# A change to a kernel

A Trainium2 kernel in raw Bass. Each change is traced through the code before it is run; then its result is given, and at the end why.

## The inputs

From the reference program:

~~~python
D_MODEL = 1024
BATCH = 1
SEQ = 256
DEPTH = 2
CHUNK = 64
N_MIXERS = 2
MIX_WIDTH = D_MODEL // 2
SGU_CHUNK = 128
SGU_HEADS = 4
SGU_HEAD_DIM = MIX_WIDTH // SGU_HEADS
CONV_WIDTH = 3
N_MEM = 256
XA_HEADS = 4
XA_HEAD_DIM = MIX_WIDTH // XA_HEADS
N_EXPERTS = 16
N_GROUPS = 4
GROUP_SIZE = N_EXPERTS // N_GROUPS
TOP_K = 2
D_EXPERT = D_MODEL // 2
N_A = (DEPTH + 1) // 2
N_B = DEPTH // 2
ALPHA = (2 * DEPTH) ** 0.25
BETA = (8 * DEPTH) ** -0.25
LN_EPS = 1e-5
H_A = 8
NOPE = 64
ROPE_D = 32
V_A = 64
Q_LORA = 256
KV_LORA = 128
W_A = H_A * V_A
H_B = 8
HD_B = 64
W_B = H_B * HD_B
H_C = 8
HD_C = 64
W_C = H_C * HD_C
DECAY_LORA = 64
AAA_LORA = 64
MV_LORA = 32
SHIFT_COLS = 3 * W_C + DECAY_LORA + AAA_LORA
ROPE_THETA = 10000.0
Q_BLOCK = 128
RWKV_DECAY_SCALE = 0.606531
GN_EPS = 64e-5
EPS = 1e-6
NEG_INF = -1e30
IN_SIZES = (Q_LORA, KV_LORA, ROPE_D, W_A,
            W_B, W_B, W_B, H_B, W_B,
            SHIFT_COLS, W_C,
            3 * D_MODEL)
IN_COLS = sum(IN_SIZES)
def setup_inputs(seed=0):
    out = dict(first_inputs(seed))
    for name, value in second_inputs(seed + 1).items():
        if name != "x":
            out[name + "_2"] = value
    return out
def setup_inputs(seed=0):
    import zlib
    import numpy as np
    out = dict(_drawn_inputs(seed))
    spreads = {}
    factors = {'sgu_ln_g': 3.352,
     'sgu_b': 2.82,
     'mla_qa_g_2': 8.0,
     'mla_kva_g_2': 8.0,
     'mla_q_g_2': 8.0,
     'mla_knope_g_2': 8.0,
     'mla_krope_g_2': 8.0,
     'fox_q_g_2': 8.0,
     'fox_k_g_2': 8.0,
     'rwkv_k_k_2': 4.502,
     'rwkv_lnx_g_2': 6.327,
     'rwkv_lnx_b_2': 6.379}
    for name, (base, spread) in spreads.items():
        noise = np.random.default_rng([zlib.crc32(name.encode()), seed]).standard_normal(out[name].shape)
        drawn = base * np.exp(spread * noise) if base else spread * noise
        out[name] = __import__('jax').numpy.asarray(drawn.astype(out[name].dtype))
    for name, factor in factors.items():
        out[name] = (out[name] * factor).astype(out[name].dtype)
    return out
~~~

## The kernel

This version passes the check below. Parts that the changes do not touch are left out, as marked.

~~~python
import concourse.bass as bass
from concourse import mybir
from contextlib import ExitStack
P = 128
T = 256
TT = T // P
D = 1024
KD = D // P
MIX = 512
KM = MIX // P
NHX = 4
XSCALE = P ** -0.5
NE, NG, GS = 16, 4, 4
F = 512
# ... lines 15 to 23 left out
CH = 64
DECAY = -0.606531
SLOT = 4096
# ... lines 27 to 32 stand in the diff
RAW = 4
UNITS = 2 * NE * PER_EXPERT
USIGS = UNITS + SPLITS
LSIGS = UNITS + RAW
GROUP_SLOTS = (("gate", 0), ("up", 0), ("gate", 1), ("up", 1), ("down", 0), ("gate", 2), ("up", 2), ("down", 1),
               ("gate", 3), ("up", 3), ("down", 2), ("down", 3))
# ... lines 39 to 51 left out
PIECE_AT = {}
# ... lines 53 to 66 left out
C_ID, C_STRICT, C_INCL, C_BLOCK, C_TRI, C_ONES, C_LEV = [P * n for n in range(7)]
# ... lines 68 to 80 left out
R_SGUG, R_SGUB, R_SGUBIAS, R_RB = 0, MIX, 2 * MIX, 3 * MIX
NROWA = R_RB + NE
# ... lines 83 to 88 left out
def two_blocks(nc, x0, x0T, memT0, sguT, wfirst0, wfirst1, wmoe, wsecond, lora, rw, consts, colp, rowa, lnrows, rows2, out):
# ... lines 90 to 94 left out
    MUL, ADD, SUB, MAX, MIN = ALU.mult, ALU.add, ALU.subtract, ALU.max, ALU.min
    ctx = ExitStack()
    with ctx:
# ... lines 98 to 100 left out
        def sem(name):
            if name not in semaphores:
                semaphores[name] = ctx.enter_context(nc.semaphore(name))
            return semaphores[name]
        def v3(ap, a):
            return ap.rearrange("p (a b) -> p a b", a=a)
# ... lines 107 to 122 left out
        x_nat = v3(sb("x_nat", TT * D), TT)
# ... lines 124 to 126 left out
        xT_hi = reduced("xT_hi", wide_at + 4 * TT * D, KD, T)
        xT_lo = reduced("xT_lo", low_at, KD, T)
# ... lines 129 to 132 left out
        rwt_hi = reduced("rwt_hi", rows_at + 4 * 2 * D, KD, NE)
        rwt_lo = reduced("rwt_lo", rwt_at, KD, NE)
# ... lines 135 to 138 left out
        small = sb("small", 640)
# ... lines 140 to 142 left out
        banks = [ctx.enter_context(nc.psum_tensor(f"bank{b}", [P, 512], f32)) for b in range(8)]
# ... lines 144 to 160 left out
        def mat(c):
            return cst[:, c:c + P]
        def mat4(c):
            return bc(mat(c).unsqueeze(1), P, 4, P)
        ident = mat(C_ID)
        def per_channel(ap, n):
            return bc(ap.unsqueeze(2), P, ap.shape[1], n)
        def per_column(ap, n):
            return bc(ap.unsqueeze(1), P, n, ap.shape[1])
        S_BN, S_MV, S_VAR, S_RSTD = small[:, 0:24], small[:, 24:28], small[:, 28:60], small[:, 60:92]
        S_MX, S_NM, S_SUM, S_RS = small[:, 92:108], small[:, 108:124], small[:, 124:140], small[:, 140:156]
        S_SC, S_SEL, S_COMB = small[:, 160:192], small[:, 192:224], small[:, 224:256]
        S_GSC, S_GRANK, S_RANK = small[:, 256:264], small[:, 264:272], small[:, 272:304]
# ... lines 174 to 179 stand in the diff
        c1 = Carve()
        memT_hi = reduced("memT_hi", arena_at, KD, T)
        c1.at += KD * T
        rowa_sb = c1(NROWA)
# ... lines 184 to 199 left out
        xg = ce(NG, KD, P)
        og_at = ce.at
        og_spill = ce(D)
        og = ce(NG, D)
        og_flat = arena[:, og_at:ce.at]
        pick = ce(TT, NG, P)
        put = ce(TT, NG, P)
        put_spill = ce(TT, P)
        sg, hh = ce(F), ce(F)
        pick_r = reduced("pick_r", arena_at + 4 * ce.at, TT, NG * P)
        ce.at += TT * NG * P
        x_hi = [reduced(f"x_hi{tt}", arena_at + 4 * (og_at + D + tt * D), D) for tt in range(TT)]
        x_lo = [reduced(f"x_lo{tt}", arena_at + 4 * (og_at + 3 * D + tt * D), D) for tt in range(TT)]
# ... lines 213 to 220 left out
        now_hi = [reduced(f"now_hi{b}", arena_at + 4 * now_at[b], KD, P) for b in range(2)]
        now_lo = [reduced(f"now_lo{b}", arena_at + 4 * (now_at[b] + KD * P), KD, P) for b in range(2)]
# ... lines 223 to 284 left out
        bank_full = [sem(f"bank_full{b}") for b in range(8)]
        bank_free = [sem(f"bank_free{b}") for b in range(8)]
        dve_step, act_step = sem("dve_step"), sem("act_step")
# ... lines 288 to 291 left out
            def next(self, name):
                self.seen[name] = self.seen.get(name, 0) + 1
                return self.seen[name]
            def sends(self, s):
                first = 1 if s in bank_free else 0
                self.sent[s.name] = self.sent.get(s.name, first) + 1
                self.last, self.value = s, self.sent[s.name]
                return 1
# ... lines 300 to 306 left out
            def reuse(self, b):
                self.uses[b] += 1
                return self.uses[b]
            def used(self, b):
                return self.uses[b] + 1
# ... lines 312 to 316 left out
        per_body = GS * PER_EXPERT
        @block.sync
        def _(sp):
# ... lines 320 to 329 left out
            for i in range(DEPTH):
# ... lines 331 to 338 left out
                with sp.Fori(0, NG // 2) as j:
                    for s in range(4 * per_body):
                        sp.wait_ge(sem("lo_ready"), j * (4 * per_body) + (LSIGS * i + s + 1))
                        r, half = s % RAW, s % 2
                        sp.dma_start(ring[:, r * HALF_SLOT:(r + 1) * HALF_SLOT],
                                     wmoe[i, j, s // 2, :, half * HALF_SLOT:(half + 1) * HALF_SLOT]).then_inc(sem(f"raw_full{r}"), 16)
                sp.wait_ge(sem("split_free"), USIGS * (i + 1))
# ... lines 346 to 363 left out
        def _(pool):
# ... lines 365 to 367 left out
            pool.dma_start(rowa_sb, rowa[0, :].partition_broadcast(P)).then_inc(sem("par_loaded"), 16)
            pool.dma_start(col, colp).then_inc(sem("par_loaded"), 16)
            pool.dma_start(rwt, rw).then_inc(sem("par_loaded"), 16)
            for n in range(2 * DEPTH):
                if n:
                    pool.wait_ge(sem("x_ready"), n)
                pool.dma_start(rows[:, 0:2 * D], lnrows[n, :].partition_broadcast(P)).then_inc(sem("rows_loaded"), 16)
                if n % 2 == 0:
                    i = n // 2
                    pool.wait_ge(sem("h_ready"), HSIGS * i + 1)
# ... lines 378 to 383 stand in the diff
                        nc.gpsimd.tensor_tensor(now_lo[g % 2], xg[:, g, :, :], now_hi[g % 2], SUB).then_inc(sem("tokens_ready"), 1)
            for l in range(DEPTH):
# ... lines 386 to 389 left out
                pool.dma_start(norm_row, rows2[l, 0:D].partition_broadcast(P)).then_inc(sem("norm_loaded"), 16)
                pool.wait_ge(sem("x_ready"), 2 * DEPTH + l)
                pool.dma_start(rows[:, D:NROWS], rows2[l, D:NROWS].partition_broadcast(P)).then_inc(sem("rows_loaded"), 16)
                pool.dma_start(lora_sb, lora[l, :, :]).then_inc(sem("lora_loaded"), 16)
        @block.tensor
        def _(pe_eng):
            pe = TensorCounts()
            def mark(ins, full):
                if full is not None:
                    ins.then_inc(bank_full[full], 1)
                elif pe.pending:
                    pe.pending -= 1
                    ins.then_inc(sem("piece_free"), 1)
            def mm(o, lhsT, rhs, start=True, stop=True, full=None, loose=False):
                mark(nc.tensor.matmul(o, lhsT, rhs, start=start, stop=stop, skip_group_check=loose), full)
            def tr(o, i, full=None):
                mark(nc.tensor.transpose(o, i, ident), full)
# ... lines 407 to 421 left out
            def transpose_tokens(src, first, second):
                for g in range(4):
                    tt, half = g // 2, g % 2
# ... lines 425 to 436 left out
            def three(o, x, w, first, last, full=None):
                mm(o, x[0], w[0], start=first, stop=False)
                mm(o, x[0], w[1], start=False, stop=False)
                mm(o, x[1], w[0], start=False, stop=last, full=full)
            def three_T(o, w, x, first, last, full=None):
                mm(o, w[0], x[0], start=first, stop=False)
                mm(o, w[0], x[1], start=False, stop=False)
                mm(o, w[1], x[0], start=False, stop=last, full=full)
            def proj_T(name, rhsT, bs, tiles=4):
                for part in range(-(-tiles // 2)):
# ... lines 447 to 451 left out
                    for m in range(n):
                        for k in range(KD):
                            end = k == KD - 1 and m == n - 1
# ... lines 455 to 457 left out
            def proj(name, lT, bs, n=512):
                for part in range(2):
                    hi, lo = piece(name, part)
                    hi, lo = v3(hi, 4), v3(lo, 4)
                    for tt in range(TT):
# ... lines 463 to 465 left out
                        for k in range(4):
                            end = part == 1 and k == 3
                            at, tok = 4 * part + k, slice(tt * P, (tt + 1) * P)
                            three(banks[b][:, 0:n], (lT[0][:, at, tok], lT[1][:, at, tok]), (hi[:, k, :], lo[:, k, :]),
                                  at == 0, end, full=b if end else None)
            def proj_whole(name, lT, bs, kt, part=0):
                for at in range(0, kt, 4):
                    w = v3(piece(name, part + at // 4), 4)
                    for tt in range(TT):
# ... lines 475 to 477 left out
                        for k in range(4):
                            end = at + k == kt - 1
# ... lines 480 to 482 left out
            for i in range(DEPTH):
# ... lines 484 to 544 left out
                for n in range(2):
                    proj_whole((f"wo{i}a", f"wo{i}b")[n], catT, (n, 2 + n), KD)
                if i + 1 < DEPTH:
                    proj("kvv1", memT, (7, 5))
                pe.close()
                transpose_tokens(x_nat, "x_first", "x_ready")
# ... lines 551 to 592 stand in the diff
                    def unit():
                        u = place[0]
                        place[0] += 1
                        pe_eng.wait_ge(sem("lo_ready"), j * (4 * per_body) + (LSIGS * i + RAW + 2 * per_body * par + u + 1))
                        return w_hi[u % SPLITS], w_lo[u % SPLITS]
                    def free_before(ins):
                        if place[0] > 1:
                            ins.then_inc(sem("split_free"), 1)
# ... lines 601 to 614 left out
                    def gate(e):
                        if e == 0:
                            pe_eng.wait_ge(sem("tokens_ready"), j * 2 + (TSIGS * i + par + 1))
                        pe_eng.wait_ge(sem("silu_done"), one + e)
                        hidden(banks[5]).then_inc(sem("gate_full"), 1)
                    def up(e):
                        pe_eng.wait_ge(sem("h_ready"), one + e)
                        hidden(banks[4]).then_inc(sem("up_full"), 1)
                    def turn(e):
                        pe_eng.wait_ge(sem("h_ready"), one + (e + 1))
                        for k in range(KM):
                            ins = nc.tensor.transpose(banks[6][:, k * P:(k + 1) * P], hh[:, k * P:(k + 1) * P], ident)
                        ins.then_inc(sem("hT_full"), 1)
                    def down(e, half):
                        if half == 0:
                            pe_eng.wait_ge(sem("hT_ready"), j * (2 * GS) + (NE * i + GS * par + e + 1))
                            if e == 0:
                                pe_eng.wait_ge(sem("og_ready"), j * 4 + (GSIGS * i + 2 * par + 2))
                        whi, wlo = unit()
                        for n in range(2):
                            for k in range(KM // 2):
                                cols = slice(k * D + n * 512, k * D + (n + 1) * 512)
                                kt = KM // 2 * half + k
                                a, ins = split_three(banks[(7, 3)[n]][:, :], hT_hi[e % 2], hT_lo[e % 2], kt, whi[:, cols], wlo[:, cols],
                                               e == 0 and kt == 0, e == GS - 1 and kt == KM - 1)
                                if n == 0 and k == 0:
# ... lines 641 to 658 stand in the diff
                        w = slot_ready(GROUP_SLOTS.index(("gate", e)), KD)
                        if e == 0:
                            pe_eng.wait_ge(sem(kind + "tokens_ready"), 1)
                        pe_eng.wait_ge(sem(kind + "silu_done"), one + e)
                        for k in range(KD):
                            ins = nc.tensor.matmul(banks[5][:, :], spill_now[:, k, :], w[:, k, :], start=k == 0, stop=k == KD - 1)
                            if e == 1 and k == 0:
                                ins.then_inc(sem(kind + "ring_free"), 1)
                        ins.then_inc(sem(kind + "gate_full"), 1)
                    def up(e):
                        w = slot_ready(GROUP_SLOTS.index(("up", e)), KD)
                        pe_eng.wait_ge(sem(kind + "h_ready"), one + e)
                        for k in range(KD):
                            ins = nc.tensor.matmul(banks[4][:, :], spill_now[:, k, :], w[:, k, :], start=k == 0, stop=k == KD - 1)
                            if e == 0 and k == 0:
                                ins.then_inc(sem(kind + "ring_free"), 1)
                        ins.then_inc(sem(kind + "up_full"), 1)
                    def turn(e):
                        pe_eng.wait_ge(sem(kind + "h_ready"), one + (e + 1))
                        for k in range(KM):
                            ins = nc.tensor.transpose(banks[6][:, k * P:(k + 1) * P], hh[:, k * P:(k + 1) * P], ident)
                            if e < GS - 1 and k == 0:
                                ins.then_inc(sem(kind + "ring_free"), 1)
                        ins.then_inc(sem(kind + "hT_full"), 1)
                    def down(e, n):
                        if n == 0:
                            down.w = slot_ready(GROUP_SLOTS.index(("down", e)), KM)
                            pe_eng.wait_ge(sem(kind + "hT_ready"), e + 1)
                        for k in range(KM):
                            ins = nc.tensor.matmul(banks[(7, 3)[n]][:, :], hT_spill[:, e % 2, k, :], down.w[:, k, n * 512:(n + 1) * 512],
                                                   start=e == 0 and k == 0, stop=e == GS - 1 and k == KM - 1)
                            if n == 0 and k == 0 and e < GS - 1:
                                ins.then_inc(sem(kind + "ring_free"), 1)
                        if n == 1:
                            ins.then_inc(sem(kind + "ring_free"), 1)
                        elif e == GS - 1:
                            ins.then_inc(sem(kind + "down_full"), 1)
                    gate(0)
                    up(0)
                    for e in range(1, GS):
                        gate(e)
                        turn(e - 1)
                        up(e)
                        down(e - 1, 0)
                        if e == GS - 1:
                            turn(e)
# ... lines 705 to 715 stand in the diff
                    for k in range(KD):
                        for tt in range(TT):
                            nc.tensor.matmul(banks[4 + k // 4][:, (k % 4) * P:(k % 4 + 1) * P], x_nat[:, tt, k * P:(k + 1) * P],
                                             pick[:, tt, 0, :], start=tt == 0, stop=tt == 1)
                    for tt in range(TT):
                        nc.tensor.matmul(banks[6][:, 0:GS], pick[:, tt, 0, :], S_C4[:, tt * GS:(tt + 1) * GS], start=tt == 0, stop=tt == 1)
                    for tt in range(TT):
                        ins = nc.tensor.transpose(banks[7][:, tt * P:(tt + 1) * P], pick[:, tt, 0, :], ident)
                    ins.then_inc(sem(kind + "gathered"), 1)
                    def spill_slot(s, kt):
                        pe_eng.wait_ge(sem(f"spill{i}_ring_full{s % 2}"), 16 * (s // 2 + 1))
                        return v3(spill_w[s % 2], kt)
# ... lines 728 to 745 stand in the diff
                    for g in range(4):
                        tt, hg = g // 2, g % 2
# ... lines 748 to 1016 left out
        def _(act_eng):
            act = Counts()
            act.shifts = 0
            def copy_out(o, b, bank_ap, func=ACT.Copy):
                act_eng.wait_ge(bank_full[b], act.next(("full", b)))
                nc.scalar.activation(o, bank_ap, func).then_inc(bank_free[b], act.sends(bank_free[b]))
# ... lines 1023 to 1025 left out
            def turned_x():
                for g in range(4):
                    tt, half = g // 2, g % 2
# ... lines 1029 to 1032 left out
            def high_to(name, more=2):
                end = min(PIECE_AT[name] + more, last_piece)
# ... lines 1035 to 1049 left out
            for i in range(DEPTH):
# ... lines 1051 to 1062 left out
                soon, later = (("u", "sv"), ("bg", "cg"))[i]
# ... lines 1064 to 1089 left out
                else:
# ... lines 1091 to 1097 left out
                    nc.scalar.activation(S_MARK[:, 0:1], cgT[:, 3, 0:1], ACT.Copy).then_inc(sem("gelu_done"), act.sends(sem("gelu_done")))
# ... lines 1099 to 1103 left out
                roots(2)
                if i + 1 < DEPTH:
# ... lines 1106 to 1126 stand in the diff
                    def high(u):
                        r = u % RAW
                        act_eng.wait_ge(sem(f"raw_full{r}"), j * (16 * per_body) + 16 * (UNITS // RAW * i + 2 * per_body // RAW * par + u // RAW + 1))
                        act_eng.wait_ge(sem("split_free"), units + (u + 1))
                        nc.scalar.activation(w_hi[u % SPLITS], ring[:, r * HALF_SLOT:(r + 1) * HALF_SLOT],
                                             ACT.Copy).then_inc(sem("hi_ready"), 1)
                    def silu(e):
                        act_eng.wait_ge(sem("gate_full"), before + (e + 1))
                        act_eng.wait_ge(sem("h_ready"), before + (i + 1 + e))
                        nc.scalar.activation(sg, banks[5][:, :], ACT.Silu).then_inc(sem("silu_done"), 1)
                    def turned(e):
# ... lines 1138 to 1151 stand in the diff
                nc.scalar.activation(og_flat[:, NG * D:NG * D + 512], banks[7][:, :], ACT.Copy).then_inc(sem("og_ready"), 1)
                act_eng.wait_ge(sem("spill_known"), i + 1)
                spilt = act_eng.value_load(spill_info[0:1, 0:1], min_val=0, max_val=NG)
                def spill_gates(kind, sums):
                    for e in range(GS):
                        act_eng.wait_ge(sem(kind + "gate_full"), e + 1)
                        act_eng.wait_ge(sem(kind + "h_ready"), e + 1)
                        nc.scalar.activation(sg, banks[5][:, :], ACT.Silu).then_inc(sem(kind + "silu_done"), 1)
                        if e:
                            act_eng.wait_ge(sem(kind + "hT_full"), e)
                            nc.scalar.activation(hT_spill[:, (e - 1) % 2, :, :], v3(banks[6][:, :], KM), ACT.Copy).then_inc(sem(kind + "hT_ready"), 1)
# ... lines 1163 to 1172 left out
                    nc.scalar.activation(S_MARK[:, 2:3], S_SC[:, 0:1], ACT.Silu).then_inc(sem(kind + "silu_done"), 1)
# ... lines 1174 to 1300 left out
        def _(dve_eng):
# ... lines 1302 to 1305 left out
            def copy_out(o, b, bank_ap):
                dve_eng.wait_ge(bank_full[b], dve.next(("full", b)))
                v.tensor_copy(o, bank_ap).then_inc(bank_free[b], dve.sends(bank_free[b]))
# ... lines 1309 to 1354 left out
            for i in range(DEPTH):
# ... lines 1356 to 1369 left out
                soon, later = (("u", "sv"), ("bg", "cg"))[i]
# ... lines 1371 to 1430 left out
                for n in range(2):
                    for tt in range(TT):
                        b = n + 2 * tt
                        dve_eng.wait_ge(bank_full[b], dve.next(("full", b)))
                        v.scalar_tensor_tensor(y_nat[:, tt, n * 512:(n + 1) * 512], x_nat[:, tt, n * 512:(n + 1) * 512], ALPHA,
                                                        banks[b][:, :], MUL, ADD).then_inc(bank_free[b], dve.sends(bank_free[b]))
                        if n:
                            tile_stats(y_nat, tt)
# ... lines 1439 to 1448 stand in the diff
                v.tensor_tensor(pairs[:, :, 3:5], sel4[:, :, 2:4], bc(sel4[:, :, 1:2], P, TT * NG, 2), ADD).then_inc(dve_step, dve.sends(dve_step))
                v.tensor_tensor(pairs[:, :, 5:6], sel4[:, :, 3:4], sel4[:, :, 2:3], ADD).then_inc(dve_step, dve.sends(dve_step))
# ... lines 1451 to 1453 left out
                def ranks(vals, a, dst):
# ... lines 1455 to 1461 left out
                    v.tensor_tensor(v3(eq, a), v3(eq, a), per_column(cst[:, C_TIE:C_TIE + GS * GS], a), MUL).then_inc(dve_step, dve.sends(dve_step))
# ... lines 1463 to 1466 left out
                    dve_eng.wait_ge(dve.last, dve.value)
                ranks(v3(S_GSC, TT), TT, S_GRANK)
# ... lines 1469 to 1477 stand in the diff
                dve_eng.wait_ge(dve.last, dve.value)
                chosen = pick_r.rearrange("p a (g t) -> p (a g) t", g=NG)
                v.tensor_tensor(chosen, per_column(cst[:, C_IOTA:C_IOTA + P], TT * NG), per_channel(S_KEY, P),
                                ALU.is_equal).then_inc(sem("slots_ready"), dve.sends(sem("slots_ready")))
                v.tensor_tensor(pick.rearrange("p a g t -> p (a g) t"), per_column(cst[:, C_IOTA:C_IOTA + P], TT * NG), per_channel(S_KEY, P),
# ... lines 1483 to 1485 left out
                v.tensor_tensor(S_COMB, S_SC, S_RANK, MUL).then_inc(dve_step, dve.sends(dve_step))
# ... lines 1487 to 1489 left out
                v.tensor_reduce(S_RS[:, 0:TT], v3(S_C4, TT), AX, ADD).then_inc(dve_step, dve.sends(dve_step))
# ... lines 1491 to 1493 left out
                v.tensor_tensor(v3(S_C4, TT), v3(S_C4, TT), per_channel(S_RS[:, 0:TT], GS), MUL).then_inc(sem("comb_ready"), dve.sends(sem("comb_ready")))
# ... lines 1495 to 1497 left out
                dve_eng.wait_ge(dve.last, dve.value)
                v.tensor_copy(spill_info[:, 0:1], S_CNT[:, 0:1]).then_inc(dve_step, dve.sends(dve_step))
# ... lines 1500 to 1513 stand in the diff
                    def low(u):
                        r = u % RAW
                        dve_eng.wait_ge(sem("hi_ready"), units + (u + 1))
                        v.tensor_tensor(w_lo[u % SPLITS], ring[:, r * HALF_SLOT:(r + 1) * HALF_SLOT],
                                        w_hi[u % SPLITS], SUB).then_inc(sem("lo_ready"), 1)
# ... lines 1519 to 1533 stand in the diff
                        low(u)
                def spill_sums(kind, sums):
                    for e in range(GS):
                        dve_eng.wait_ge(sem(kind + "up_full"), e + 1)
                        dve_eng.wait_ge(sem(kind + "silu_done"), e + 2)
# ... lines 1539 to 1545 stand in the diff
                v.tensor_copy(og_flat[:, NG * D + 512:(NG + 1) * D], banks[3][:, :]).then_inc(sem("og_ready"), 1)
                dve_eng.wait_ge(sem("spill_known"), i + 1)
                spilt = dve_eng.value_load(spill_info[0:1, 0:1], min_val=0, max_val=NG)
                with dve_eng.If(spilt > 0):
                    kind = f"spill{i}_"
                    v.tensor_reduce(S_KMAX, v3(S_KEY, TT), AX, MAX).then_inc(sem(kind + "places"), 1)
# ... lines 1552 to 1554 left out
                    v.tensor_copy(S_BIG[:, 0:1], S_KEY[:, 0:1]).then_inc(sem(kind + "h_ready"), 1)
                    dve_eng.wait_ge(sem(kind + "copied"), 3)
                    spill_sums(kind, og_spill[:, 512:D])
                for b in range(4):
                    half = slice((b % 2) * 512, (b % 2 + 1) * 512)
# ... lines 1560 to 1599 left out
            def shift(l, first, tiles, dcol=dcol):
# ... lines 1601 to 1603 left out
                for m in range(tiles):
                    mu = 12 + l * CP_LAYER + first + m
                    ins = v.scalar_tensor_tensor(sh[:, first + m, :], dcol[:, m, :], col[:, mu:mu + 1], pcol[:, m, 1:T + 1], MUL, ADD)
# ... lines 1607 to 1637 left out
            def merge_half(n):
                half = slice(n * 512, (n + 1) * 512)
# ... lines 1640 to 1645 left out
            def gated_y(tt):
                tok = slice(tt * P, (tt + 1) * P)
                dve_eng.wait_ge(bank_full[0], dve.next(("full", 0)))
                v.tensor_tensor(oT_c[:, :, tok], v3(banks[0][:, :], 4), gates[:, 0, :, tok], MUL).then_inc(bank_free[0], dve.sends(bank_free[0]))
            def merge(first):
                dve_eng.wait_ge(sem("sgm_ready"), dve.next("sgm_ready"))
                for n in range(2):
                    for tt in range(TT):
                        b = n + 2 * tt
                        dve_eng.wait_ge(bank_full[b], dve.next(("full", b)))
                        half = slice(n * 512, (n + 1) * 512)
# ... lines 1657 to 1661 left out
            for l in range(DEPTH):
# ... lines 1663 to 1670 left out
                for tt in range(TT):
                    ins = v.scalar_tensor_tensor(y_nat[:, tt, :], x_nat[:, tt, :], S_RSTD[:, tt:tt + 1], norm_row, MUL, MUL)
# ... lines 1673 to 1977 left out
    for at, f in ((C_COS, np.cos), (C_SIN, np.sin)):
# ... lines 1979 to 2013 left out
    at = np.cumsum([0, LAT, MIX, MIX, MIX, MIX, NH, MIX, MIX, MIX, MIX, 128, MIX])
# ... lines 2015 to 2057 left out
~~~

## The check

Each version is built for the chip and then run in the instruction-level simulator with its race detector on. The run must end, and the outputs must be finite and agree with the reference within bounds. A version can fail by a data race, a semaphore race, a deadlock, NaN or inf, wrong values, a read of memory that it has not written, or a refusal by the build. The simulator fills memory that was never written with NaN and refuses most reads of bytes that still belong to an earlier tile.

## Change 1, to the kernel above

~~~diff
--- before.py
+++ after.py
@@ -27,6 +27,10 @@
 PER_EXPERT = 3
 HSIGS = NE + 1
 GSIGS = 2 * (NG + 1)
+LATER_DVE = ("sums", "k0", "k2", "k4", "k6")
+LATER_ACT = ("put0", "put1", "k1", "k3", "k5", "k7")
+LATER = ("sums", "put0", "put1", "k0", "k1", "k2", "k3", "k4", "k5", "k6", "k7")
+LATER_BANK = {name: (1, 2, 0)[n % 3] for n, name in enumerate(LATER)}
 TSIGS = NG
 HALF_SLOT = SLOT // 2
 SPLITS = 3
@@ -174,6 +178,7 @@
         S_BIG, S_BIG2 = small[:, 304:432], small[:, 432:560]
         S_KEY, S_C4, S_CG, S_CNT = small[:, 560:568], small[:, 568:576], small[:, 576:592], small[:, 592:596]
         S_CGS, S_KMAX = small[:, 596:600], small[:, 604:606]
+        S_TURN = small[0:NE, 304:560]
         spill_info = ctx.enter_context(nc.sbuf_tensor("spill_info", [P, 2], mybir.dt.int32))[:, :]
         S_POOL = small[:, 608:610]
         S_MARK = small[:, 600:604]
@@ -378,6 +383,9 @@
                     pool.wait_ge(sem("silu_done"), HSIGS * i + 1)
                     nc.gpsimd.memset(S_POOL[:, 0:1], 0.0).then_inc(sem("tokens_ready"), 1)
                     for g in range(1, NG):
+                        if g == 1:
+                            pool.wait_ge(sem("later_dve"), len(LATER_DVE) * (i + 1))
+                            pool.wait_ge(sem("later_act"), len(LATER_ACT) * (i + 1))
                         pool.wait_ge(sem("h_ready"), HSIGS * i + 1 + GS * (g - 1))
                         nc.gpsimd.tensor_copy(now_hi[g % 2], xg[:, g, :, :]).then_inc(sem("pool_step"), 1)
                         pool.wait_ge(sem("pool_step"), (NG - 1) * i + g)
@@ -551,42 +559,63 @@
                 if i == 0:
                     pe_eng.wait_ge(sem("router_split"), 1)
                 pe_eng.wait_ge(bank_free[5], pe.reuse(5))
-                bank = banks[5]
-                for tt in range(TT):
-                    for k in range(KD):
-                        tok = slice(tt * P, (tt + 1) * P)
-                        three(bank[:, tt * NE:(tt + 1) * NE], (xT_hi[:, k, tok], xT_lo[:, k, tok]), (rwt_hi[:, k, :], rwt_lo[:, k, :]),
-                              k == 0, k == KD - 1, full=5 if tt and k == KD - 1 else None)
+                for k in range(KD):
+                    three_T(banks[5][0:NE, 0:T], (rwt_hi[:, k, :], rwt_lo[:, k, :]), (xT_hi[:, k, :], xT_lo[:, k, :]),
+                            k == 0, k == KD - 1, full=5 if k == KD - 1 else None)
+                pe_eng.wait_ge(sem("scores_ready"), pe.next("scores_ready"))
+                pe_eng.wait_ge(bank_free[1], pe.reuse(1))
+                nc.tensor.transpose(banks[1][:, 0:NE], S_TURN[:, 0:P], ident[0:NE, 0:NE]).then_inc(sem("split_free"), SPLITS)
+                mark(nc.tensor.transpose(banks[1][:, NE:2 * NE], S_TURN[:, P:T], ident[0:NE, 0:NE]), 1)
                 pe_eng.wait_ge(sem("group_ready"), pe.next("group_ready"))
                 pe_eng.wait_ge(bank_free[0], pe.reuse(0))
                 bank = banks[0]
                 chosen = [S_GRANK[:, tt * NG:(tt + 1) * NG] for tt in range(TT)]
-                nc.tensor.matmul(bank[:, 0:NG], mat(C_TRI), chosen[0], start=True, stop=True).then_inc(sem("split_free"), SPLITS)
+                mm(bank[:, 0:NG], mat(C_TRI), chosen[0])
                 for at, second in ((NG, C_TRI), (2 * NG, C_ONES)):
                     mm(bank[:, at:at + NG], mat(C_ONES), chosen[0], stop=False)
                     mm(bank[:, at:at + NG], mat(second), chosen[1], start=False, full=0 if at > NG else None)
                 pe_eng.wait_ge(sem("slots_ready"), pe.next("slots_ready"))
-                for k, b in enumerate((0, 5, 1, 6, 2, 7, 3, 5)):
+                for half, b in enumerate((0, 5)):
                     pe_eng.wait_ge(bank_free[b], pe.reuse(b))
-                    for tt in range(TT):
-                        mm(banks[b][:, :], x_hi[tt][:, k * P:(k + 1) * P], pick_r[:, tt, :], start=tt == 0, stop=False)
-                        mm(banks[b][:, :], x_lo[tt][:, k * P:(k + 1) * P], pick_r[:, tt, :], start=False, stop=tt == 1,
-                           full=b if tt else None)
-                pe_eng.wait_ge(sem("comb_ready"), pe.next("comb_ready"))
-                pe_eng.wait_ge(bank_free[4], pe.reuse(4))
-                for g in range(NG):
-                    for tt in range(TT):
-                        mm(banks[4][:, g * GS:(g + 1) * GS], pick[:, tt, g, :], S_C4[:, tt * GS:(tt + 1) * GS],
-                           start=tt == 0, stop=tt == 1, full=4 if tt and g == NG - 1 else None)
-                for tt in range(TT):
-                    b = 6 + tt
-                    pe_eng.wait_ge(bank_free[b], pe.reuse(b))
-                    for g in range(NG):
-                        tr(banks[b][:, g * P:(g + 1) * P], pick[:, tt, g, :], full=b if g == NG - 1 else None)
+                    for k4 in range(4):
+                        k, o = 4 * half + k4, banks[b][:, k4 * P:(k4 + 1) * P]
+                        for tt in range(TT):
+                            nc.tensor.matmul(o, x_hi[tt][:, k * P:(k + 1) * P], pick_r[:, tt, 0:P], start=tt == 0, stop=False)
+                            ins = nc.tensor.matmul(o, x_lo[tt][:, k * P:(k + 1) * P], pick_r[:, tt, 0:P], start=False, stop=tt == 1)
+                    ins.then_inc(sem("first_full"), 1)
                 pe_eng.wait_ge(sem("spill_known"), i + 1)
                 spilt = pe_eng.value_load(spill_info[0:1, 0:1], min_val=0, max_val=NG)
-                for b in range(8):
+                for b in (1, 2, 3, 4, 6, 7):
                     pe_eng.wait_ge(bank_free[b], pe.used(b))
+                def later(name):
+                    n = LATER.index(name)
+                    if n >= 3:
+                        before = LATER[n - 3]
+                        if before in LATER_DVE:
+                            pe_eng.wait_ge(sem("later_dve"), len(LATER_DVE) * i + LATER_DVE.index(before) + 1)
+                        else:
+                            pe_eng.wait_ge(sem("later_act"), len(LATER_ACT) * i + LATER_ACT.index(before) + 1)
+                    bank = banks[LATER_BANK[name]]
+                    if name == "sums":
+                        pe_eng.wait_ge(sem("comb_ready"), pe.next("comb_ready"))
+                        for g in range(NG):
+                            for tt in range(TT):
+                                ins = nc.tensor.matmul(bank[:, g * GS:(g + 1) * GS], pick[:, tt, g, :], S_C4[:, tt * GS:(tt + 1) * GS],
+                                                       start=tt == 0, stop=tt == 1)
+                    elif name in ("put0", "put1"):
+                        for g in range(NG):
+                            ins = nc.tensor.transpose(bank[:, g * P:(g + 1) * P], pick[:, int(name[3]), g, :], ident)
+                    else:
+                        k = int(name[1])
+                        for tt in range(TT):
+                            nc.tensor.matmul(bank[:, P:NG * P], x_hi[tt][:, k * P:(k + 1) * P], pick_r[:, tt, P:NG * P], start=tt == 0, stop=False)
+                            ins = nc.tensor.matmul(bank[:, P:NG * P], x_lo[tt][:, k * P:(k + 1) * P], pick_r[:, tt, P:NG * P],
+                                                   start=False, stop=tt == 1)
+                    ins.then_inc(sem("later_full"), 1)
+                def put_groups(b, groups, end):
+                    for g in groups:
+                        mm(banks[b][:, :], put[:, b // 2, g, :], og[:, g, (b % 2) * 512:(b % 2 + 1) * 512], start=g == 0, stop=False,
+                           full=b if end and g == NG - 1 else None, loose=True)
                 def split_products(j, par):
                     one = j * (2 * GS) + (HSIGS * i + GS * par + 1)
                     place = [0]
@@ -641,18 +670,59 @@
                                     free_before(a)
                         if e == GS - 1 and half == 1:
                             ins.then_inc(sem("split_free"), 1)
-                    gate(0)
-                    up(0)
-                    for e in range(1, GS):
-                        gate(e)
-                        turn(e - 1)
-                        up(e)
-                        down(e - 1, 0)
-                        if e == GS - 1:
-                            turn(e)
-                        down(e - 1, 1)
-                    down(GS - 1, 0)
-                    down(GS - 1, 1)
+                    if j == 0 and par == 0:
+                        gate(0)
+                        later("sums")
+                        up(0)
+                        later("put0")
+                        gate(1)
+                        turn(0)
+                        later("put1")
+                        up(1)
+                        later("k0")
+                        down(0, 0)
+                        later("k1")
+                        down(0, 1)
+                        later("k2")
+                        gate(2)
+                        turn(1)
+                        later("k3")
+                        up(2)
+                        later("k4")
+                        down(1, 0)
+                        later("k5")
+                        down(1, 1)
+                        later("k6")
+                        gate(3)
+                        later("k7")
+                        turn(2)
+                        up(3)
+                    else:
+                        gate(0)
+                        up(0)
+                        gate(1)
+                        turn(0)
+                        up(1)
+                        down(0, 0)
+                        down(0, 1)
+                        gate(2)
+                        turn(1)
+                        up(2)
+                        down(1, 0)
+                        down(1, 1)
+                        if j and par:
+                            pe_eng.wait_ge(sem("og_ready"), GSIGS * i + 2 * NG)
+                            for b in range(3):
+                                pe_eng.wait_ge(bank_free[b], pe.reuse(b))
+                                put_groups(b, range(NG - 1), False)
+                        gate(3)
+                        turn(2)
+                        up(3)
+                    down(2, 0)
+                    turn(3)
+                    down(2, 1)
+                    down(3, 0)
+                    down(3, 1)
                 def spill_products(kind, slot_ready):
                     one = 1
                     def gate(e):
@@ -705,11 +775,13 @@
                         down(e - 1, 1)
                     down(GS - 1, 0)
                     down(GS - 1, 1)
-                pe_eng.wait_ge(sem("first_tokens"), i + 1)
-                with pe_eng.Fori(0, NG // 2) as j:
+                pe_eng.wait_ge(sem("first_tokens"), 2 * (i + 1))
+                for j in range(NG // 2):
                     split_products(j, 0)
                     split_products(j, 1)
+                pe_eng.wait_ge(bank_free[3], pe.reuse(3))
                 pe_eng.wait_ge(sem("og_ready"), GSIGS * (i + 1))
+                put_groups(3, range(NG - 1), False)
                 with pe_eng.If(spilt > 0):
                     kind = f"spill{i}_"
                     pe_eng.wait_ge(sem(kind + "slots_ready"), 1)
@@ -728,18 +800,12 @@
                     spill_products(kind, spill_slot)
                     pe_eng.wait_ge(sem(kind + "og0_ready"), 1)
                     pe_eng.wait_ge(sem(kind + "og1_ready"), 1)
-                for b in range(4):
-                    pe_eng.wait_ge(bank_free[b], pe.reuse(b))
-                    for g in range(NG - 1 - b // 2):
-                        mm(banks[b][:, :], put[:, b // 2, g, :], og[:, g, (b % 2) * 512:(b % 2 + 1) * 512], start=g == 0, stop=False, loose=True)
                 with pe_eng.If(spilt > 0):
                     for b in range(4):
                         nc.tensor.matmul(banks[b][:, :], put_spill[:, b // 2, :], og_spill[:, (b % 2) * 512:(b % 2 + 1) * 512],
                                          start=False, stop=False, skip_group_check=True)
                 for b in range(4):
-                    for g in range(NG - 1 - b // 2, NG):
-                        mm(banks[b][:, :], put[:, b // 2, g, :], og[:, g, (b % 2) * 512:(b % 2 + 1) * 512], start=False,
-                           full=b if g == NG - 1 else None, loose=True)
+                    put_groups(b, (NG - 1,), True)
             def turn_qk(kdim):
                 pe_eng.wait_ge(sem("qk_ready"), pe.next("qk_ready"))
                 for src, bs in ((qn, (0, 1, 5, 6)), (kn, (2, 3, 7, 5))):
@@ -1106,21 +1172,25 @@
                     for tt, b in ((0, 7), (1, 5)):
                         copy_out(vmem[:, tt, :], b, banks[b][:, :])
                 turned_x()
-                act_eng.wait_ge(bank_full[5], act.next(("full", 5)))
-                nc.scalar.activation(S_SC, banks[5][:, 0:TT * NE], ACT.Sigmoid).then_inc(bank_free[5], act.sends(bank_free[5]))
-                act_eng.wait_ge(act.last, act.value)
-                nc.scalar.activation(S_MARK[:, 1:2], S_SC[:, 0:1], ACT.Copy).then_inc(sem("scores_ready"), act.sends(sem("scores_ready")))
                 for tt in range(TT):
                     nc.scalar.activation(x_hi[tt], x_nat[:, tt, :], ACT.Copy).then_inc(sem("x_hi_ready"), 1)
-                nc.scalar.activation(S_MARK[:, 2:3], S_SC[:, 0:1], ACT.Silu).then_inc(act_step, act.sends(act_step))
-                for k, b in ((1, 5), (3, 6), (5, 7), (7, 5)):
-                    copy_out(xg[:, :, k, :], b, v3(banks[b][:, :], NG))
+                act_eng.wait_ge(bank_full[5], act.next(("full", 5)))
+                nc.scalar.activation(S_TURN, banks[5][0:NE, 0:T], ACT.Sigmoid).then_inc(bank_free[5], act.sends(bank_free[5]))
                 act_eng.wait_ge(act.last, act.value)
-                nc.scalar.activation(S_MARK[:, 2:3], S_SC[:, 0:1], ACT.Copy).then_inc(sem("silu_done"), 1)
-                act_eng.wait_ge(sem("h_ready"), HSIGS * i + 1)
-                nc.scalar.activation(now_hi[0], xg[:, 0, :, :], ACT.Copy).then_inc(sem("first_hi"), 1)
-                for tt in range(TT):
-                    copy_out(put[:, tt, :, :], 6 + tt, v3(banks[6 + tt][:, :], NG))
+                nc.scalar.activation(S_MARK[0:NE, 1:2], S_TURN[:, 0:1], ACT.Copy).then_inc(sem("scores_ready"), act.sends(sem("scores_ready")))
+                nc.scalar.activation(S_MARK[:, 2:3], S_MARK[:, 0:1], ACT.Silu).then_inc(sem("silu_done"), 1)
+                def later(name):
+                    bank = banks[LATER_BANK[name]]
+                    act_eng.wait_ge(sem("later_full"), len(LATER) * i + LATER.index(name) + 1)
+                    if name in ("put0", "put1"):
+                        ins = nc.scalar.activation(put[:, int(name[3]), :, :], v3(bank[:, :], NG), ACT.Copy)
+                    else:
+                        ins = nc.scalar.activation(xg[:, 1:NG, int(name[1]), :], v3(bank[:, P:NG * P], NG - 1), ACT.Copy)
+                    ins.then_inc(sem("later_act"), 1)
+                def first_tokens():
+                    for half, b in enumerate((0, 5)):
+                        act_eng.wait_ge(sem("first_full"), 2 * i + half + 1)
+                        nc.scalar.activation(now_hi[0][:, 4 * half:4 * half + 4, :], v3(banks[b][:, :], 4), ACT.Copy).then_inc(sem("first_hi"), 1)
                 def split_gates(j, par):
                     before = j * (2 * GS) + (NE * i + GS * par)
                     units = j * (4 * per_body) + (USIGS * i + 2 * per_body * par)
@@ -1138,14 +1208,28 @@
                         act_eng.wait_ge(sem("hT_full"), before + (e + 1))
                         nc.scalar.activation(hT_hi[e % 2], v3(banks[6][:, :], KM), ACT.Copy).then_inc(sem("hT_hi_ready"), 1)
                     def sums_before(e):
-                        nc.scalar.activation(og_flat[:, bass.ds(j * (2 * D) + par * D, 512)], banks[7][:, :], ACT.Copy).then_inc(sem("og_ready"), 1)
+                        at = j * (2 * D) + par * D
+                        nc.scalar.activation(og_flat[:, at:at + 512], banks[7][:, :], ACT.Copy).then_inc(sem("og_ready"), 1)
                     steps = {4: ((silu, 0), (sums_before, 0)), 8: ((silu, 1), (turned, 0)), 14: ((silu, 2), (turned, 1)),
                              20: ((silu, 3), (turned, 2)), 23: ((turned, 3),)}
-                    for u in range(2 * per_body):
+                    if j == 0 and par == 0:
+                        evicted = {7: "put0", 9: "put1", 12: "k1", 15: "k3", 18: "k5", 20: "k7"}
+                        high(0)
+                        high(1)
+                        first_tokens()
+                        high(2)
+                    else:
+                        evicted = {}
+                        high(0)
+                        high(1)
+                        high(2)
+                    for u in range(3, 2 * per_body):
+                        if u in evicted:
+                            later(evicted[u])
                         for step, e in steps.get(u, ()):
                             step(e)
                         high(u)
-                with act_eng.Fori(0, NG // 2) as j:
+                for j in range(NG // 2):
                     split_gates(j, 0)
                     split_gates(j, 1)
                 act_eng.wait_ge(sem("split_free"), USIGS * (i + 1))
@@ -1439,10 +1523,14 @@
                 dve_eng.wait_ge(sem("rows_loaded"), 16 * (2 * i + 1))
                 layer_norm(y_nat, x_nat, rows[:, 0:D], rows[:, D:2 * D], "x_first", "x_ready")
                 turned_x()
-                v.memset(S_BIG2[:, 1:2], 0.0).then_inc(sem("lo_ready"), RAW)
-                dve_eng.wait_ge(sem("scores_ready"), dve.next("scores_ready"))
+                v.memset(small[:, 612:613], 0.0).then_inc(sem("lo_ready"), RAW)
+                for tt in range(TT):
+                    dve_eng.wait_ge(sem("x_hi_ready"), TT * i + tt + 1)
+                    v.tensor_tensor(x_lo[tt], x_nat[:, tt, :], x_hi[tt], SUB).then_inc(dve_step, dve.sends(dve_step))
+                dve_eng.wait_ge(bank_full[1], dve.next(("full", 1)))
                 sel4 = v3(S_SEL, TT * NG)
-                v.tensor_tensor(v3(S_SEL, TT), v3(S_SC, TT), per_column(rowa_sb[:, R_RB:R_RB + NE], TT), ADD).then_inc(dve_step, dve.sends(dve_step))
+                v.tensor_tensor(v3(S_SEL, TT), v3(banks[1][:, 0:TT * NE], TT), per_column(rowa_sb[:, R_RB:R_RB + NE], TT), ADD).then_inc(dve_step, dve.sends(dve_step))
+                v.tensor_copy(S_SC, banks[1][:, 0:TT * NE]).then_inc(bank_free[1], dve.sends(bank_free[1]))
                 dve_eng.wait_ge(dve.last, dve.value)
                 pairs = v3(S_BIG[:, 0:48], TT * NG)
                 v.tensor_tensor(pairs[:, :, 0:3], sel4[:, :, 1:4], bc(sel4[:, :, 0:1], P, TT * NG, 3), ADD).then_inc(dve_step, dve.sends(dve_step))
@@ -1469,9 +1557,6 @@
                 v.tensor_scalar(S_GRANK, S_GRANK, 0.5, None, ALU.is_lt).then_inc(sem("group_ready"), dve.sends(sem("group_ready")))
                 ranks(sel4, TT * NG, S_RANK)
                 v.tensor_scalar(S_RANK, S_RANK, 1.5, None, ALU.is_lt).then_inc(dve_step, dve.sends(dve_step))
-                for tt in range(TT):
-                    dve_eng.wait_ge(sem("x_hi_ready"), TT * i + tt + 1)
-                    v.tensor_tensor(x_lo[tt], x_nat[:, tt, :], x_hi[tt], SUB).then_inc(dve_step, dve.sends(dve_step))
                 dve_eng.wait_ge(bank_full[0], dve.next(("full", 0)))
                 v.tensor_tensor(S_KEY, banks[0][:, 0:TT * NG], S_GRANK, MUL).then_inc(dve_step, dve.sends(dve_step))
                 v.tensor_scalar(S_CNT, banks[0][:, TT * NG:TT * NG + NG], P + 0.5, None, ALU.is_gt).then_inc(bank_free[0], dve.sends(bank_free[0]))
@@ -1500,14 +1585,22 @@
                 v.tensor_scalar(S_CNT[:, 1:2], S_CNT[:, 0:1], -1.0, 0.0, ADD, MAX).then_inc(dve_step, dve.sends(dve_step))
                 dve_eng.wait_ge(dve.last, dve.value)
                 v.tensor_copy(spill_info[:, 1:2], S_CNT[:, 1:2]).then_inc(sem("spill_known"), dve.sends(sem("spill_known")))
-                for k, b in ((0, 0), (2, 1), (4, 2), (6, 3)):
-                    copy_out(xg[:, :, k, :], b, v3(banks[b][:, :], NG))
-                copy_out(S_CG, 4, banks[4][:, 0:NE])
-                dve_eng.wait_ge(dve.last, dve.value)
-                v.tensor_copy(S_BIG[:, 0:1], S_CG[:, 0:1]).then_inc(sem("h_ready"), 1)
-                dve_eng.wait_ge(sem("silu_done"), HSIGS * i + 1)
-                dve_eng.wait_ge(sem("first_hi"), i + 1)
-                v.tensor_tensor(now_lo[0], xg[:, 0, :, :], now_hi[0], SUB).then_inc(sem("first_tokens"), 1)
+                v.tensor_copy(S_BIG[:, 0:1], S_KEY[:, 0:1]).then_inc(sem("h_ready"), 1)
+                def first_tokens():
+                    for half, b in enumerate((0, 5)):
+                        dve_eng.wait_ge(sem("first_hi"), 2 * i + half + 1)
+                        v.tensor_tensor(now_lo[0][:, 4 * half:4 * half + 4, :], v3(banks[b][:, :], 4), now_hi[0][:, 4 * half:4 * half + 4, :],
+                                        SUB).then_inc(sem("first_tokens"), 1)
+                    v.tensor_copy(S_BIG[:, 0:1], banks[0][:, 0:1]).then_inc(bank_free[0], 1)
+                    v.tensor_copy(S_BIG[:, 1:2], banks[5][:, 0:1]).then_inc(bank_free[5], 1)
+                def later(name):
+                    bank = banks[LATER_BANK[name]]
+                    dve_eng.wait_ge(sem("later_full"), len(LATER) * i + LATER.index(name) + 1)
+                    if name == "sums":
+                        ins = v.tensor_copy(S_CG, bank[:, 0:NE])
+                    else:
+                        ins = v.tensor_copy(xg[:, 1:NG, int(name[1]), :], v3(bank[:, P:NG * P], NG - 1))
+                    ins.then_inc(sem("later_dve"), 1)
                 def split_sums(j, par):
                     before = j * (2 * GS) + (NE * i + GS * par)
                     units = j * (4 * per_body) + (UNITS * i + 2 * per_body * par)
@@ -1519,15 +1612,28 @@
                     def hidden(e):
                         dve_eng.wait_ge(sem("up_full"), before + (e + 1))
                         dve_eng.wait_ge(sem("silu_done"), before + (i + 2 + e))
-                        v.scalar_tensor_tensor(hh, banks[4][:, :], S_CG[:, bass.ds(j * (2 * GS) + (GS * par + e), 1)], sg, MUL, MUL).then_inc(sem("h_ready"), 1)
+                        at = j * (2 * GS) + (GS * par + e)
+                        if at == 0:
+                            dve_eng.wait_ge(sem("later_dve"), len(LATER_DVE) * i + 1)
+                        v.scalar_tensor_tensor(hh, banks[4][:, :], S_CG[:, at:at + 1], sg, MUL, MUL).then_inc(sem("h_ready"), 1)
                     def turned(e):
                         dve_eng.wait_ge(sem("hT_hi_ready"), before + (e + 1))
                         v.tensor_tensor(hT_lo[e % 2], v3(banks[6][:, :], KM), hT_hi[e % 2], SUB).then_inc(sem("hT_ready"), 1)
                     def sums_before(e):
-                        v.tensor_copy(og_flat[:, bass.ds(j * (2 * D) + (par * D + 512), 512)], banks[3][:, :]).then_inc(sem("og_ready"), 1)
+                        at = j * (2 * D) + (par * D + 512)
+                        v.tensor_copy(og_flat[:, at:at + 512], banks[3][:, :]).then_inc(sem("og_ready"), 1)
                     steps = {6: (hidden, 0), 7: (sums_before, 0), 8: (turned, 0), 10: (hidden, 1), 14: (turned, 1), 16: (hidden, 2), 20: (turned, 2),
                              22: (hidden, 3), 23: (turned, 3)}
-                    for u in range(2 * per_body):
+                    if j == 0 and par == 0:
+                        evicted = {5: "sums", 11: "k0", 13: "k2", 17: "k4", 19: "k6"}
+                        low(0)
+                        first_tokens()
+                    else:
+                        evicted = {}
+                        low(0)
+                    for u in range(1, 2 * per_body):
+                        if u in evicted:
+                            later(evicted[u])
                         if u in steps:
                             step, e = steps[u]
                             step(e)
@@ -1539,7 +1645,7 @@
                         v.scalar_tensor_tensor(hh, banks[4][:, :], S_CGS[:, e:e + 1], sg, MUL, MUL).then_inc(sem(kind + "h_ready"), 1)
                     dve_eng.wait_ge(sem(kind + "ring_free"), per_body)
                     v.tensor_copy(sums, banks[3][:, :]).then_inc(sem(kind + "og1_ready"), 1)
-                with dve_eng.Fori(0, NG // 2) as j:
+                for j in range(NG // 2):
                     split_sums(j, 0)
                     split_sums(j, 1)
                 dve_eng.wait_ge(sem("split_free"), USIGS * (i + 1))
~~~

### Trace

**1. Hunks in order.**
- Constants: `LATER*` lists, with `LATER_BANK` cycling banks 1, 2, 0.
- `S_TURN = small[0:NE, 304:560]`, over `S_BIG` and `S_BIG2`.
- Pool: waits on `later_dve` and `later_act` before group 1.
- PE router: transposed scores in bank 5, turned through bank 1. `split_free` += 3 moves to the first transpose.
- PE gather: group 0 goes to banks 0 and 5 under `first_full`. The rest moves into `later(...)` inside the first body.
- PE put: `put_groups` runs partly in the last body.
- ACT: sigmoid to `S_TURN`, `first_tokens`, evictions, Python loops.
- DVE: early `x_lo`, scores read from bank 1, `first_tokens`, evictions, static columns.

**2. Router shapes.** `three_T` gives lhsT [128,16] and rhs [128,256], so the output is 16 partitions by 256 fp32, 1 KiB of bank 5. The two transposes take [16,128] with a [16,16] identity and give [128,16] each, at columns 0 and 16 of bank 1. These are legal, and DVE reads one PSUM operand in the `S_SEL` add.

**3. `S_TURN` over `S_BIG`: can DVE overwrite it before PE reads it?** DVE writes `pairs` only after `wait_ge(bank_full[1], ...)`, set by the second transpose. Matmuls complete in program order, so both reads are done. The old marker `S_BIG2[:, 1:2]` has moved to column 612, inside `small` (640 wide) and outside `S_POOL` (608:610).

**4. Splits.** `split_free` still gets 3 per layer, so USIGS holds. `lo_ready` still gets RAW per layer. Which memory `w_hi` shares is left out.

**5. Start of the first body: does it deadlock?** ACT runs `high(0)`, `high(1)`, `first_tokens`; DVE runs `low(0)`, `first_tokens`; PE has already signalled `first_full` twice. PE then passes `first_tokens >= 2`. `gate(0)` needs units 0 and 1, and `low(1)` follows DVE's `first_tokens`. ACT `high(3)` waits for `split_free` 4, released as unit 0 is consumed. ACT's `put0` at u=7 has `later_full` 2 after `up(0)`. No cycle appears.

**6. `later` bank reuse.** `sums`, `put0`, `put1` take banks 1, 2, 0; `k0` (n=3) takes bank 1 and waits for `sums` to leave. `k7` (n=10) takes bank 2 after `k4`. Banks 1 and 2 are covered first by `used(b)`. In the last body `put_groups` writes banks 0 to 2. Pool's waits for 5 and 6 evictions come before group 1's tokens, and PE's later `tokens_ready` carries that order.

**7. Bank 0 in `put1`.** DVE `first_tokens` has `v.tensor_copy(S_BIG[:, 0:1], banks[0][:, 0:1]).then_inc(bank_free[0], 1)`, after the `first_tokens` signals. Can PE write bank 0 under that read? `turn(0)` precedes `later("put1")` and waits for `h_ready` from `hidden(0)`, a later DVE instruction on a strict FIFO. That orders bank 0.

**8. Bank 5 in `gate(0)`: does the same order hold?** DVE's last instruction in `first_tokens` is `v.tensor_copy(S_BIG[:, 1:2], banks[5][:, 0:1]).then_inc(bank_free[5], 1)`. PE waits for `first_tokens` 2, which the second subtraction raises before either tiny copy. The list `(1, 2, 3, 4, 6, 7)` of `bank_free` waits leaves out 5. `gate(0)` then waits for `tokens_ready` (Pool memset after ACT's `silu_done`), `silu_done`, and `lo_ready` for unit 0, raised by `low(0)` before the copies. None follows the read of bank 5. Unit 1's `lo_ready` does, since `low(1)` comes after. Where `hidden` fetches unit 1 lies in left-out lines; if it fetches per half, as `down` does, the first matmul into bank 5 is unordered with DVE's read. The Trainium skill's PSUM page says two engines on one bank and quadrant at once collide. This is a strong possibility, not yet certain.

**9. The literal increments: do the counters still match?** `sends` keeps `sent` per `Counts` object and sets `value`, which later waits use. Previously bank 0's gather went through `copy_out` with `dve.sends(bank_free[0])`. Now it is `then_inc(bank_free[0], 1)` with no `sends`. PE's count needs this free (`reuse(0)` for TRI, for half 0, for put), so the semaphore truly advances while `dve.sent` stays one behind.

**10. Layer 1 with that deficit.** Let bank 0 have been freed k times before layer 1's `S_CNT`. The semaphore stands at 1+k, counting the initial one that `first = 1` implies. DVE recorded only k−1 sends, so `sent` is k, and the `S_CNT` send makes `value` k+1. The next line after `S_CNT`, the printed `dve_eng.wait_ge(dve.last, dve.value)`, asks `bank_free[0] >= k+1`, already true before `S_CNT` finishes.

**11. What that wait protected.** `S_KEY` is written two instructions earlier, with only `dve_step` raised. The following `v.tensor_tensor(chosen, ..., per_channel(S_KEY, P), ALU.is_equal)` reads it. No effective wait remains between writer and reader. The VectorE page of the Trainium skill says a same-engine read after write is not made safe by the drain and needs a semaphore, though one intervening DVE op was measured to remove the staleness. Values may therefore survive, but the ordering is gone. Layer 0 is exact, so this first shows in layer 1.

**12. The same on ACT.** Bank 5 is now freed once per layer by DVE, which `act.sent` does not see. In layer 1 the wait after the sigmoid on `bank_free[5]` is one too low. The next line copies `S_TURN[:, 0:1]` into `S_MARK`, directly behind the sigmoid that writes `S_TURN`. No other wait stands between them.

**13. Remaining places.** `og` shares bytes with `x_hi`/`x_lo`. The second body's `sums_before` writes og_flat from D upward. `k7` is before `up(3)` on PE, and DVE's `hidden(3)` waits for `up_full` 4; ACT waits for `k7` itself. That closes. The `S_CG` read waits for `later_dve` 1. `og_ready` 2·NG = 8 counts the `sums_before` of all four bodies, so groups 0 to 2 are present.

**14. Weighing.** No deadlock or illegal operand was found. The bank 5 overlap in layer 0 comes first if `hidden` starts on unit 0. The stale-count waits in layer 1 leave `S_KEY` and `S_TURN` reads unordered on every schedule. Both are unordered accesses, so the forecast is that the race detector reports a data race.

Verdict before the run: it fails with a data race (chance of passing: 10 in 100).

### Result

The version failed with a data race.

~~~text
RaceCondition: Single-core race (core 0)
WRITE(small) without proper synchronization with prior op WRITE(small) which is DVE instruction #125, but this WRITE is only synchronized with DVE instructions through #123.
Prior Instruction I-13182 : DVE TensorCopy out=[dt.float32@small_set+304:[[640, 128], [1, 1]]] in=[dt.float32@small_set+560:[[640, 128], [1, 1]]]  update:S[h_ready]++1
Current Instruction I-13189 : DVE TensorCopy out=[dt.float32@small_set+304:[[640, 128], [1, 1]]] in=[dt.float32@bank0_set:[[512, 128], [1, 1]]]  update:S[bank_free0]++1
~~~

## Trying a fix

The message names two DVE copies into column 304 of `small`, which is `S_BIG[:, 0:1]`. I-13182, DVE #125, copies `S_KEY` there and raises `h_ready`; I-13189, the new bank 0 marker of `first_tokens`, writes there again. DVE is synchronized only through #123, because no wait between them covers #125. The change's marker set this off. A repair needs either a wait or another scratch column; `S_BIG[:, 2:3]` costs no wait and the marker value is unused. Steps 8, 9 and 12 name related slips, mended too: PE enters `gate(0)` without the bank 5 free, and the literal frees leave the DVE and ACT counts short. Also, `put_groups(3, ...)` opens bank 3 before `spill_products`, whose `down` overwrites it; it moves behind that block.

~~~diff
--- before.py
+++ after.py
@@ -777,4 +777,5 @@
                     down(GS - 1, 1)
                 pe_eng.wait_ge(sem("first_tokens"), 2 * (i + 1))
+                pe_eng.wait_ge(bank_free[5], pe.used(5))
                 for j in range(NG // 2):
                     split_products(j, 0)
@@ -782,5 +783,4 @@
                 pe_eng.wait_ge(bank_free[3], pe.reuse(3))
                 pe_eng.wait_ge(sem("og_ready"), GSIGS * (i + 1))
-                put_groups(3, range(NG - 1), False)
                 with pe_eng.If(spilt > 0):
                     kind = f"spill{i}_"
@@ -801,4 +801,5 @@
                     pe_eng.wait_ge(sem(kind + "og0_ready"), 1)
                     pe_eng.wait_ge(sem(kind + "og1_ready"), 1)
+                put_groups(3, range(NG - 1), False)
                 with pe_eng.If(spilt > 0):
                     for b in range(4):
@@ -1192,4 +1193,5 @@
                         act_eng.wait_ge(sem("first_full"), 2 * i + half + 1)
                         nc.scalar.activation(now_hi[0][:, 4 * half:4 * half + 4, :], v3(banks[b][:, :], 4), ACT.Copy).then_inc(sem("first_hi"), 1)
+                    act.sent[bank_free[5].name] += 1
                 def split_gates(j, par):
                     before = j * (2 * GS) + (NE * i + GS * par)
@@ -1592,5 +1594,5 @@
                         v.tensor_tensor(now_lo[0][:, 4 * half:4 * half + 4, :], v3(banks[b][:, :], 4), now_hi[0][:, 4 * half:4 * half + 4, :],
                                         SUB).then_inc(sem("first_tokens"), 1)
-                    v.tensor_copy(S_BIG[:, 0:1], banks[0][:, 0:1]).then_inc(bank_free[0], 1)
+                    v.tensor_copy(S_BIG[:, 2:3], banks[0][:, 0:1]).then_inc(bank_free[0], dve.sends(bank_free[0]))
                     v.tensor_copy(S_BIG[:, 1:2], banks[5][:, 0:1]).then_inc(bank_free[5], 1)
                 def later(name):
~~~

Columns 305 and 306 were last written before #123, so both markers are ordered. The bank 5 wait counts a free that DVE raises before `low(1)`, so it adds no cycle, and both engines' counts match the semaphores again in layer 1. The chief risk is a second fault hidden so far: `now_hi` is written while `pick_r`, `x_hi` and `x_lo` are still read, and the placement of `now_at` is not printed. Layer 1 has not been reached either. Chance of passing: 66 in 100.

The patched version passed the check.

The run confirms that another scratch column cures the fault for the check; it was not run on a chip. It tests none of the extra hunks alone. "A repair needs either a wait or another scratch column" is too narrow: the two subtractions could raise `bank_free[0]` and `bank_free[5]` in place of `first_tokens`, with PE waiting for those, and both copies go (not run). That columns 305 and 306 were "last written before #123" guesses at left-out lines, and so does the claim that both engines' counts match the semaphores again in layer 1. PE gives up entering `gate(0)` before DVE's bank 5 copy.

## Why change 1 failed

The rule that decides is the checker's: two writes of DVE to the same bytes need a wait or an explicit drain that covers the first, and program order alone does not do. It comes from the message. DVE's waits on `first_hi` and `hi_ready` are met by increments that ACT raises without having waited for the marker, so they do not cover it.

Before change 1 the `h_ready` marker also wrote `S_BIG[:, 0:1]`, but the next printed dummy write there stood in the spill branch, after the waits of the expert loop.

For this pair both values are dummies that no printed line reads.

On a chip. Only the checker objects to this; by the code and the pages no harm to the result on a chip follows (not run).

The trace in hindsight. The kind of failure was right, the cause wrong. Step 7 quoted the faulty copy but checked only its bank 0 read, not its output `S_BIG[:, 0:1]`. Step 14 is false in "The bank 5 overlap in layer 0 comes first": the reported copy stands before the bank 5 copy in DVE's order, whichever unit `hidden` starts on.

Step 8 rested on where `hidden` fetches its units, in left-out lines. Steps 9 to 12 rested on `Counts` lines and earlier bank users that are partly left out, so "on every schedule" in step 14 is not established. The runs settle neither doubt: the patched version mends both places together with the fault. The trace also did not follow bank 3, where `put_groups(3, ...)` stood before the `down` of `spill_products`; the result does not show whether that branch was entered.

To carry over. When a change adds dummy copies just to carry a semaphore increment, check the output address of each as well as its input: a scratch column that the same engine has just written needs a wait or an explicit drain that covers that earlier write to satisfy the race detector.
